# A change to a kernel

A Trainium2 kernel in Tile. Each change is traced through the code before it is run; then its result is given, and at the end why.

## The inputs

From the reference program:

~~~python
D_MODEL = 1024
BATCH = 1
SEQ = 256
DEPTH = 2
HEAD_DIM = 64
ATTN_HEADS = 8
ATTN_WIDTH = ATTN_HEADS * HEAD_DIM
GLA_HEADS = 4
GLA_DK = 64
GLA_DV = 128
GLA_K_WIDTH = GLA_HEADS * GLA_DK
GLA_V_WIDTH = GLA_HEADS * GLA_DV
GLA_GATE_RANK = 16
GLA_TAU = 16.0
GLA_CHUNK = 64
MIX_WIDTH = ATTN_WIDTH + GLA_V_WIDTH
IN_WIDTH = 3 * ATTN_WIDTH + 2 * GLA_K_WIDTH + 2 * GLA_V_WIDTH + GLA_GATE_RANK
D_FF = -(-8 * D_MODEL // (3 * 256)) * 256
ROPE_THETA = 500000.0
ROPE_DIM = HEAD_DIM // 4
DILATED_PATTERNS = ((128, 1), (512, 4), (2048, 16))
N_PATTERNS = len(DILATED_PATTERNS)
N_KEYS = DILATED_PATTERNS[0][0] // DILATED_PATTERNS[0][1] + 1
Q_BLOCK = 128
RMS_EPS = 1e-6
F32 = jnp.float32
DEPTH_2 = 1
N_HEADS_FOX = 8
N_HEADS_MOBA = 8
FOX_WIDTH = N_HEADS_FOX * HEAD_DIM
MOBA_WIDTH = N_HEADS_MOBA * HEAD_DIM
MIX_WIDTH_2 = FOX_WIDTH + MOBA_WIDTH
IN_WIDTH_2 = 3 * FOX_WIDTH + 3 * MOBA_WIDTH + N_HEADS_FOX
MOBA_BLOCK = 256
MOBA_TOPK = 3
MOBA_Q_CHUNK = 64
TOP_K = 4
def setup_inputs(seed=0):
    out = dict(first_inputs(seed))
    for name, value in second_inputs(seed + 1).items():
        if name != "x":
            out[name + "_2"] = value
    return out
def setup_inputs(seed=0):
    import zlib
    import numpy as np
    out = dict(_drawn_inputs(seed))
    spreads = {}
    factors = {'b_ada_2': 4.525,
     'g_pre_mix_2': 6.004,
     'g_post_mix_2': 5.861,
     'b_forget_2': 8.0,
     'rel_bias_2': 3.91,
     'g_pre_ffn_2': 2.726,
     'g_post_ffn_2': 8.0,
     'b_router_2': 6.478,
     'b_gate_up_2': 8.0,
     'b_down_2': 52.876}
    for name, (base, spread) in spreads.items():
        noise = np.random.default_rng([zlib.crc32(name.encode()), seed]).standard_normal(out[name].shape)
        drawn = base * np.exp(spread * noise) if base else spread * noise
        out[name] = jnp.asarray(drawn.astype(out[name].dtype))
    for name, factor in factors.items():
        out[name] = (out[name] * factor).astype(out[name].dtype)
    return out
~~~

## The kernel

This version passes the check below. Parts that the changes do not touch are left out, as marked.

~~~python
import math
from contextlib import ExitStack, contextmanager
import numpy as np
import concourse.bass as bass
import concourse.tile as tile
from concourse import mybir
F32 = mybir.dt.float32
BF16 = mybir.dt.bfloat16
F32R = mybir.dt.float32r
I32 = mybir.dt.int32
U32 = mybir.dt.uint32
AF = mybir.ActivationFunctionType
# ... lines 13 to 16 left out
P = 128
T = 256
D = 1024
KC = D // P
DFF = 2816
NF = DFF // P
NE = 32
NEG = -1e30
EPS = 1e-6
LEVELS = (128, 64, 32, 16, 8, 4, 2)
AHEAD = 2
# ... lines 28 to 34 stand in the diff
NCST = C_CAU + T
C_IOTA = P
def constants():
    c = np.zeros((P, NCST), np.float32)
    p = np.arange(P)
    half = 8
    inv = (np.float32(500000.0) ** (-(np.arange(half, dtype=np.float32) * np.float32(2.0)) / np.float32(16))).astype(np.float32)
    for t in range(2):
        ang = (p + P * t).astype(np.float32)[:, None] * inv[None, :]
        c[:, C_ROPE + 16 * t: C_ROPE + 16 * t + 8] = np.cos(ang)
        c[:, C_ROPE + 16 * t + 8: C_ROPE + 16 * t + 16] = np.sin(ang)
    dist = P + p[:, None] - np.arange(T)[None, :]
    mult = ((dist >= 0) & (dist <= 128)).astype(np.int64)
# ... lines 48 to 58 left out
    for i, n in enumerate(LEVELS):
# ... lines 60 to 64 left out
        same = (u // n) == (t // n)
# ... lines 66 to 81 left out
def kernel_body(ctx, tc, I, out, stop=None, dbg=None):
    nc = tc.nc
    V, S, G, TE = nc.vector, nc.scalar, nc.gpsimd, nc.tensor
    cpool = ctx.enter_context(tc.tile_pool(name="cpool", bufs=1))
    xpool = ctx.enter_context(tc.tile_pool(name="xpool", bufs=1))
    spool = ctx.enter_context(tc.tile_pool(name="spool", bufs=4))
# ... lines 88 to 92 left out
    order = {}
    def nm(s):
        uid[0] += 1
        return f"{s}_{uid[0]}"
    def ps():
        return psum.tile([P, 512], F32, tag="ps", name=nm("ps"))
    def wtile():
        return ring.tile([P, 2048], F32, tag="w", name=nm("w"))
    def small(n, tag, dtype=F32, bufs=4):
        return spool.tile([P, n], dtype, tag=tag, name=nm(tag), bufs=bufs)
    h = cpool.tile([P, 2, D], F32, tag="h", name="h")
    nc.sync.dma_start(h[:, 0, :], I["x"][0:P, :])
    idio = cpool.tile([P, 2 * P], F32, name="idio")
    nc.scalar.dma_start(idio, I["idio"])
    ident = idio[:, :P]
    mhalf = cpool.tile([P, 4], F32, name="mhalf")
    G.memset(mhalf, -0.5)
# ... lines 110 to 116 stand in the diff
    lastd = dram.tile([1, D], F32, name="lastd")
    homed = dram.tile([2, P, D], F32, name="homed")
    cumd = dram.tile([8, T], F32, name="cumd")
    def rstd_from(ss, width):
        n = ss.shape[1]
        r = small(4, "rstd")
        G.tensor_scalar(out=r[:, :n], in0=ss, scalar1=1.0 / width, scalar2=EPS, op0=ALU.mult, op1=ALU.add)
        G.tensor_tensor(out=r[:, :n], in0=r[:, :n], in1=mhalf[:, :n], op=ALU.pow)
        return r
    def square_sum(src, dst, scale=1.0):
        S.activation(jpool.tile([P, 512], BF16, tag="junk", name=nm("junk"))[:, :src.shape[1]], src, AF.Square, scale=scale, accum_out=dst)
    def rstd_row(halves, junk=None):
        ss, r = small(2, "ss"), small(4, "rstd")
        for i, a in enumerate(halves):
            if junk is None:
                square_sum(a, ss[:, i:i + 1], 1.0 / 32.0)
            else:
                S.activation(junk(), a, AF.Square, scale=1.0 / 32.0, accum_out=ss[:, i:i + 1])
        G.tensor_scalar(out=r[:, :1], in0=ss[:, 0:1], scalar1=ss[:, 1:2], scalar2=EPS, op0=ALU.add, op1=ALU.add)
        G.tensor_tensor(out=r[:, :1], in0=r[:, :1], in1=mhalf[:, :1], op=ALU.pow)
        return r
    def gain(row, queue=nc.scalar):
        g = npool.tile([P, D], F32, tag="gain", name=nm("gain"), bufs=3)
# ... lines 140 to 143 left out
    def normed(t, gn, dst=None, shift=None):
        xn = dst if dst is not None else npool.tile([P, D], F32, tag="xn", name=nm("xn"), bufs=3)
        if shift is not None:
            for a, b, g in zip(halves(xn), halves(h[:, t, :]), halves(gn)):
                V.tensor_tensor(out=a, in0=b, in1=g, op=ALU.mult)
        if gn is first_gain:
            ss = small(1, "ss1")
            S.activation(npool.tile([P, D], BF16, tag="mod", name=nm("junk")), h[:, t, :], AF.Square, accum_out=ss)
            r = rstd_from(ss, D)
        else:
            r = rstd_row(halves(h[:, t, :]))
        for i, a in enumerate(halves(xn)):
            if shift is not None:
                V.scalar_tensor_tensor(a, a, r[:, 0:1], halves(shift)[i], ALU.mult, ALU.add)
            else:
                order[V] = V.scalar_tensor_tensor(a, halves(h[:, t, :])[i], r[:, 0:1], halves(gn)[i], ALU.mult, ALU.mult)
        return xn
    class Split:
        def __init__(self, hi, lo):
            self.hi, self.lo = hi, lo
        def h(self, kc, tok=slice(0, T)):
            return self.hi[kc // 4][:, kc % 4, tok]
        def l(self, kc, tok=slice(0, T)):
            return self.lo[kc // 4][:, kc % 4, tok]
        def fill(self, src, groups, tok):
            for i, g in enumerate(groups):
                q = ps()
                for j in range(4):
                    TE.transpose(q[:, j * P:(j + 1) * P], src[:, (4 * i + j) * P:(4 * i + j + 1) * P], ident)
                qv = q.rearrange("p (a b) -> p a b", a=4)
                hv = self.hi[g][:, :, tok]
                order[S] = S.copy(hv, qv)
                order[V] = V.tensor_tensor(out=self.lo[g][:, :, tok], in0=qv, in1=hv.bitcast(F32), op=ALU.subtract)
# ... lines 177 to 180 left out
    def post_norm(t, banks, gp):
        r = rstd_row(banks)
        mg = npool.tile([P, D], F32, tag="xn", name=nm("mg"), bufs=3)
        for a, b, g in zip(halves(mg), banks, halves(gp)):
            V.tensor_tensor(out=a, in0=b, in1=g, op=ALU.mult)
        for a, b in zip(halves(h[:, t, :]), halves(mg)):
            V.scalar_tensor_tensor(a, b, r[:, 0:1], a, ALU.mult, ALU.add)
    class Piece:
        def __init__(self, raw, store=None):
            self.raw, self.store, self.w = raw, store, None
        def split(self):
            if self.w is None:
                if self.store is not None:
# ... lines 194 to 206 left out
        TE.matmul(o, lhsT=ah, rhs=bh, start=first, stop=False)
        TE.matmul(o, lhsT=al, rhs=bh, start=False, stop=False)
        order[TE] = TE.matmul(o, lhsT=ah, rhs=bl, start=False, stop=last)
# ... lines 210 to 225 left out
    def mm_tok(o, x, piece, k0, nk, ks, t):
        wh, wl = piece.split()
        for k in range(2):
            kc = k0 + k
# ... lines 230 to 233 left out
        for kc in range(KC):
# ... lines 235 to 237 left out
        for _ in range(n):
# ... lines 239 to 247 left out
    class First:
# ... lines 249 to 252 left out
        def load(self, parts=1):
            self.pieces = [load_tok(w, c, 0, parts) + load_tok(w, c, 4, parts) for w, c in self.at]
# ... lines 255 to 286 left out
    def gemm_feat(w, c0, x, evac, todo):
        for i in range(2):
            for j, p in enumerate(load_feat(w, c0 + 256 * i)):
# ... lines 290 to 293 left out
    class Out:
# ... lines 295 to 297 left out
        def load(self, g):
            return [(half, 4 * g + 2 * i, p) for half in range(2) for i, p in enumerate(load_tok(self.w, half * 512, 4 * g))]
        def front(self, x, todo):
            self.banks = [[ps(), ps()] for _ in range(2)]
            for half, k0, p in self.load(0):
# ... lines 303 to 305 left out
            self.back = self.load(1)
        def rear(self, x, t, ready=None):
            for i, (half, k0, p) in enumerate(self.back):
                mm_tok(self.banks[t][half], x, p, k0, KC, (0, KC - 1), t)
                if i == 1 and ready is not None:
                    ready()
    def attention(qT, kbd, v1, bias, dst):
        sa, sb, sc = [], [], []
        for u in range(4):
# ... lines 315 to 317 left out
            def scores(t=t, h0=h0, nk=nk, st=st):
                s = st["s"] = mix.tile([P, 4, T], F32, tag="s", name=nm("s"), bufs=2)
                for pr in range(2):
# ... lines 321 to 324 left out
                    V.tensor_tensor(out=s[:, 2 * pr:2 * pr + 2, :nk], in0=qv, in1=bias(t, h0 + 2 * pr, 2), op=ALU.add)
# ... lines 326 to 329 left out
                for j in range(4):
                    S.activation(s[:, j, :nk], s[:, j, :nk], AF.Exp, bias=nmx[:, j:j + 1])
            def transposes(t=t, st=st):
                s = st["s"]
                pT = st["pT"] = mix.tile([P, 2, 4, P], F32, tag="pT", name=nm("pT"), bufs=2)
                for kt in range(t + 1):
                    q = ps()
                    for j in range(4):
                        TE.transpose(q[:, j * P:(j + 1) * P], s[:, j, kt * P:(kt + 1) * P], ident)
                    (V.tensor_copy if kt else S.copy)(pT[:, kt].rearrange("p a b -> p (a b)"), q)
# ... lines 340 to 349 left out
            sa.append(scores)
            sb.append(transposes)
            sc.append(values)
        return sa, sb, sc
    def qk_transpose(src, t, dst, diag, scale):
        q = ps()
        for b in range(4):
            TE.transpose(q[:, b * P:(b + 1) * P], src[:, b * P:(b + 1) * P], ident)
        qv = q.rearrange("p (b k) -> p b k", b=4)
        if diag:
            for a in range(2):
                rows = slice(64 * a, 64 * a + 64)
                (V.tensor_copy if a else S.copy)(dst[rows, :, a, toks(t)], qv[rows])
        else:
            S.activation(dst[:, :, toks(t)], qv, AF.Copy, scale=scale)
# ... lines 365 to 372 stand in the diff
        V.tensor_tensor(out=v[:, :, 0, :], in0=a[:, :, 0, :], in1=b[:, :, 1, :], op=ALU.subtract)
        V.tensor_tensor(out=v[:, :, 1, :], in0=a[:, :, 1, :], in1=b[:, :, 0, :], op=ALU.add)
    def log_sigmoid(dst, z, shape, post):
        e = mix.tile(shape, F32, tag="pT", name=nm("lse"), bufs=2)
        V.scalar_tensor_tensor(e, z, -1.0, z, ALU.mult, ALU.min)
        S.activation(e, e, AF.Exp)
        S.activation(e, e, AF.Ln, bias=1.0)
        V.scalar_tensor_tensor(e, z, 0.0, e, ALU.min, ALU.subtract)
        V.tensor_scalar_mul(dst, e, post)
    ada = {"at": 0, "m": None}
    def ada_step():
# ... lines 384 to 394 left out
        for k in range(4):
            w, c = r[:, k * 512:(k + 1) * 512], cond[:, 4 * half + k:4 * half + k + 1]
            if half + k:
                V.scalar_tensor_tensor(m, w, c, m, ALU.mult, ALU.add)
            else:
                V.tensor_scalar(out=m, in0=w, scalar1=c, scalar2=None, op0=ALU.mult)
        if half:
# ... lines 402 to 405 left out
            if i == 5:
                q = ps()
                TE.transpose(q[0:24, :P], col, ident)
                V.tensor_tensor(out=row, in0=row, in1=q[0:24, :P], op=ALU.add)
                nc.scalar.dma_start(modd.rearrange("a (b f) -> (a b) f", f=P)[4 * g - 20:4 * g + 4], row)
    def mod_row(part, tag="xn", bufs=3):
        g = npool.tile([P, D], F32, tag=tag, name=nm("mod"), bufs=bufs)
        nc.scalar.dma_start(g, modd[part].partition_broadcast(P))
        return g
    def mixer1(lay, x, start, late, done, ready, gains):
        w = I["w_in"][lay]
        todo = []
        def tile_(shape, tag, bufs=1, dtype=F32):
            return mix.tile(shape, dtype, tag=tag, name=nm(tag), bufs=bufs)
        def f32r(tag, bufs=1, n=1024):
# ... lines 421 to 426 left out
        G.memset(kbd, 0.0)
        def rotated(o, t):
            a = tile_([P, 512], "s", 2)
            S.copy(a, o)
# ... lines 431 to 435 left out
        todo.append(start.run(x, [lambda: (f32r("big", 4), f32r("big", 4))] * 2 + [lambda: (f32r("pT", 2), f32r("pT", 2)), lambda: (f32r("A"), f32r("sr"))], late, first))
# ... lines 437 to 440 left out
        G.memset(v1[:, :, :, 64:65], 1.0)
        att = tile_([P, 2, 512], "att")
        def bias(t, h0, n):
            b = cst[:, C_DIL + (P if t == 0 else 0):C_DIL + T]
            return b.unsqueeze(1).to_broadcast([P, n, (t + 1) * P])
        sa, sb, sc = attention(qT, kbd, v1, bias, att)
# ... lines 447 to 460 left out
        gl = tile_([P, 2, T], "gl", 1, F32R)
# ... lines 462 to 590 left out
    def ffn1(lay, x, start, late, done, ready):
# ... lines 592 to 603 left out
        for b in range(2, NF // 2):
            ws = [load_feat(I[name][lay], b * 256) for name in ("w_gate", "w_up")]
# ... lines 606 to 641 left out
        order = list(range(NF - 4, NF)) + list(range(NF - 8, NF - 4))
# ... lines 643 to 649 left out
    with ExitStack() as cx:
# ... lines 651 to 654 left out
            return Split(two(xpool.tile([P, KC, T], F32R, tag="xh", name=nm("xh"))), two(xpool.tile([P, KC, T], F32R, tag="xl", name=nm("xl"))))
# ... lines 656 to 667 left out
        def early():
# ... lines 669 to 671 left out
            rb = mix.tile([P, 8], F32, tag="kx", name="rb", bufs=2)
# ... lines 673 to 699 left out
        for lay in range(2):
# ... lines 701 to 707 left out
            nxt = xT()
            done = finish(lambda g=g: g["post"], lambda g=g: g["pre"], None, nxt)
            with tc.tile_pool(name="mix", bufs=1, side="right", reuse_waits="tile") as mix:
# ... lines 711 to 724 left out
            nxt = xT()
            done = finish(lambda g=g: g["post"], lambda g=g: g["pre"], (lambda g=g: g["shift"]) if lay else None, nxt)
            with tc.tile_pool(name="ffn", bufs=1, side="right", reuse_waits="tile") as ffn:
# ... lines 728 to 731 left out
        def mixer2(x, start, late, done):
            w = I["w_in_2"]
            todo = []
            def tile_(shape, tag, bufs=1, dtype=F32):
                return mix.tile(shape, dtype, tag=tag, name=nm(tag), bufs=bufs)
# ... lines 737 to 787 left out
            ba, bb, bc = attention(qT_b, kbd_b, v1_b, bias_b, att[1])
# ... lines 789 to 806 left out
            def rear():
# ... lines 808 to 818 left out
                rest = done(1, end.banks[1])
# ... lines 820 to 842 left out
        def late_mix(late=late):
# ... lines 844 to 853 left out
            G.tensor_tensor(out=gf[:, 0:8], in0=gf[:, 0:8], in1=gf[:, 8:16], op=ALU.mult)
# ... lines 855 to 859 left out
        xm = xpool.tile([P, 2, D], F32, tag="xh", name="xm")
        xf = xpool.tile([P, KC, T], F32, tag="xl", name="xf")
        def shifted_bias():
            rc, q = g["router"], ps()
            for kc in range(KC):
                TE.matmul(q[:, :NE], lhsT=g["gf"][:, 16 + kc:17 + kc].to_broadcast([P, P]), rhs=rc[:, kc * NE:(kc + 1) * NE], start=kc == 0, stop=kc == KC - 1)
            b = rc[:, KC * NE:KC * NE + NE]
            V.tensor_tensor(out=b, in0=b, in1=q[:, :NE], op=ALU.add)
        def done(t, banks):
# ... lines 869 to 871 left out
            mg = npool.tile([P, D], F32, tag="xn", name=nm("mg"), bufs=3)
            ht, xt = halves(h[:, t, :]), halves(xm[:, t, :])
            for a, b, c in zip(halves(mg), banks, halves(g["post"])):
                order["mg"] = V.tensor_tensor(out=a, in0=b, in1=c, op=ALU.mult)
            def rest():
                for i, a in enumerate(halves(mg)):
                    V.scalar_tensor_tensor(ht[i], a, r[:, 0:1], ht[i], ALU.mult, ALU.add)
                    V.tensor_tensor(out=xt[i], in0=ht[i], in1=halves(g["pre"])[i], op=ALU.mult)
                g.setdefault("r", []).append(rstd_row(ht))
            return rest
        def columns(t):
            for c in range(0, KC, 4):
                q = ps()
                for j in range(4):
                    TE.transpose(q[:, j * P:(j + 1) * P], xm[:, t, (c + j) * P:(c + j + 1) * P], ident)
                S.copy(xf[:, c:c + 4, toks(t)], q.rearrange("p (a b) -> p a b", a=4))
        def rows(t):
            for a, b in zip(halves(xm[:, t, :]), halves(g["shift"])):
                V.scalar_tensor_tensor(a, a, g["r"][t][:, 0:1], b, ALU.mult, ALU.add)
        iot = idio[:, C_IOTA:C_IOTA + NE]
        def logits(t):
            if t == 0:
                rw = g["rw"] = npool.tile([P, 512], F32, tag="xn", name="rw", bufs=3)
                G.memset(rw[:, :P], 1.0)
                g["xt"] = [ps() for _ in range(2)]
                g["lg"] = []
            q = ps()
            for kc in range(KC):
                order[TE] = TE.matmul(q[:, :NE], lhsT=xf[:, kc, t * P:(t + 1) * P], rhs=g["router"][:, kc * NE:(kc + 1) * NE], start=kc == 0, stop=kc == KC - 1)
            g["lg"].append(q)
        def route(t):
            rw, q, br = g["rw"], g["lg"][t], g["router"][:, KC * NE:KC * NE + NE]
            sel, lg, ex = (rw[:, P + NE * (3 * t + i):P + NE * (3 * t + i + 1)] for i in range(3))
            V.scalar_tensor_tensor(lg, q[:, :NE], g["r"][t][:, 0:1], br, ALU.mult, ALU.add)
            top = spool.tile([P, 8], F32, tag="top", name=nm("top"), bufs=1)
            V.max(top, lg)
            ntop = spool.tile([P, 1], F32, tag="ntop", name=nm("ntop"), bufs=2)
            V.tensor_scalar_mul(ntop, top[:, 0:1], -1.0)
            eg = spool.tile([P, 4], F32, tag="eg", name=nm("eg"), bufs=1)
            se = spool.tile([P, 1], F32, tag="se", name=nm("se"), bufs=2)
            S.activation(eg, top[:, 0:4], AF.Exp, bias=ntop[:, 0:1], accum_out=se)
            S.activation(ex, lg, AF.Exp, bias=ntop[:, 0:1])
            ix = spool.tile([P, 8], U32, tag="ix", name=nm("ix"), bufs=1)
            V.max_index(ix, top, lg)
            ixf = spool.tile([P, 8], F32, tag="ixf", name=nm("ixf"), bufs=1)
            V.tensor_scalar_add(ixf, ix, 1.0)
            V.tensor_scalar(out=sel, in0=iot, scalar1=ixf[:, 0:1], scalar2=None, op0=ALU.is_equal)
            for j in range(1, 4):
                V.scalar_tensor_tensor(sel, iot, ixf[:, j:j + 1], sel, ALU.is_equal, ALU.add)
            g.setdefault("gates", []).append((ex, se, sel))
        def gates(t):
            ex, se, sel = g["gates"][t]
            V.reciprocal(se, se)
            V.scalar_tensor_tensor(gate[:, t, :], ex, se[:, 0:1], sel, ALU.mult, ALU.mult)
        def onehot(dst, slot0, pm, g=None):
            order[V] = V.tensor_scalar(out=dst, in0=idio[:, C_IOTA + slot0:C_IOTA + slot0 + dst.shape[1]], scalar1=pm, scalar2=g, op0=ALU.is_equal,
                            op1=ALU.bypass if g is None else ALU.mult)
# ... lines 929 to 939 stand in the diff
            ones = rw[:, :P]
            sel = [rw[:, P + 3 * NE * i:P + 3 * NE * i + NE] for i in range(2)]
            q = ps()
            if t:
                TE.matmul(q[:, :NE], lhsT=ones, rhs=sel[0], start=True, stop=False)
            TE.matmul(q[:, :NE], lhsT=tri, rhs=sel[t], start=t == 0, stop=True)
            V.scalar_tensor_tensor(posm[:, t, :], q[:, :NE], 1.0, sel[t], ALU.add, ALU.mult)
            if t:
                q = ps()
                for i in range(2):
                    TE.matmul(q[:, :NE], lhsT=ones, rhs=sel[i], start=i == 0, stop=i == 1)
                V.tensor_copy(cnt[:, :NE], q[:, :NE])
                V.tensor_reduce(out=cnt[:, NE:NE + 1], in_=q[:, :NE], axis=AX.X, op=ALU.max)
        mixb = cx.enter_context(tc.tile_pool(name="mixb", bufs=1))
        with tc.tile_pool(name="mix", bufs=1, side="right", reuse_waits="tile") as mix:
# ... lines 955 to 957 left out
        def etile():
            i = RING2[turn[0] % len(RING2)]
# ... lines 960 to 962 left out
            if i == HOME:
                return cpool.tile([P, 2048], F32, tag="h", name=nm("w2"))
            return (ring2 if i < 8 else ring3).tile([P, 2048], F32, tag=f"w{i}", name=nm("w2"))
        class Expert:
            def __init__(self, up, down, split=False, queue=nc.sync):
                self.up, self.down, self.ws, self.wd, self.split, self.queue = up, down, [], [], split, queue
            def load(self, n):
                for _ in range(n):
                    r = etile()
                    if len(self.ws) < KC:
                        self.queue.dma_start(r, self.up(len(self.ws)))
                        self.ws.append(r)
                    else:
                        k = len(self.wd)
                        if self.split and k == KC // 2 - 1:
                            for i in range(2):
                                self.queue.dma_start(r[:, i * D:(i + 1) * D], self.down(k).rearrange("(p k) f -> p k f", k=2)[:, i])
                        else:
                            self.queue.dma_start(r.rearrange("p (k f) -> p k f", k=2), self.down(k).rearrange("(p k) f -> p k f", k=2))
                        self.wd.append(r)
            def rest(self):
                self.load(KC + KC // 2 - len(self.ws) - len(self.wd))
        def expert(e):
            return Expert(lambda kc: I["w_gate_up"][e, kc * P:(kc + 1) * P, :], lambda b: I["w_down_2"][e, b * 256:(b + 1) * 256, :], e == NE - 1)
        first = expert(0)
        first.load(EARLY)
        rear()
        if stop == "mix2":
            return dump(h)
    with ExitStack() as cx:
        mo = cx.enter_context(tc.tile_pool(name="mo", bufs=2, reuse_waits="tile"))
        for t in range(2):
            nc.scalar.dma_start(homed[t], h[:, t, :])
        bb = mo.tile([P, 2, 512], F32R, name="bb", bufs=1)
        now = mo.tile([P, 6, NE], F32, name="now", bufs=1)
        qe = mo.tile([P, 2, NE], F32, name="qe", bufs=1)
# ... lines 999 to 1009 stand in the diff
            for kc in kcs:
                for b in range(2):
                    for a in range(2):
# ... lines 1013 to 1018 stand in the diff
            for b in range(2):
                TE.matmul(banks[b], lhsT=pick.rearrange("p a n -> p (a n)"), rhs=bb[:, b, :], start=False, stop=False)
# ... lines 1021 to 1033 stand in the diff
            for i in range(4):
                TE.transpose(q[:, i * P:(i + 1) * P], av[:, i // 2, i % 2, :], ident)
            aT = mo2.tile([P, 4, P], F32, tag="aT", name=nm("aT"), bufs=1)
            S.copy(aT.rearrange("p a b -> p (a b)"), q)
            qs = [ps(), ps()]
            at = [slice(64 * (b ^ j), 64 * (b ^ j) + 64) for b in range(2)]
            for f in range(KC):
                for b, q in enumerate(qs):
                    c0 = (f % 2) * D + b * 512
                    TE.matmul(q[at[b], :], lhsT=aT[:, f % 4, 64 * (f // 4):64 * (f // 4) + 64], rhs=wd[f // 2][:, c0:c0 + 512], start=f == 0, stop=f == KC - 1)
            for b, q in enumerate(qs):
                S.copy(y[0][at[b], b, :], q[at[b], :])
                V.tensor_tensor(out=y[1][at[b], b, :], in0=q[at[b], :], in1=y[0][at[b], b, :].bitcast(F32), op=ALU.subtract)
        def places():
# ... lines 1048 to 1054 stand in the diff
            return pT
# ... lines 1056 to 1062 stand in the diff
                    copy(gs[64 * i:64 * i + 64, j:j + 1], q[64 * j:64 * j + 64, j:j + 1])
            return gs
        def turned(pT, pg):
            n = pg.shape[2]
            q = ps()
            for t in range(2):
                TE.transpose(q[0:n, t * P:(t + 1) * P], pg[:, t, :], ident)
            S.copy(pT[0:n, :], q[0:n, :T])
        def sums(q, pT, y, t, b, first):
            for i in range(2):
                TE.matmul(q, lhsT=pT[:, b, toks(t)], rhs=y[i][:, b, :], start=first and i == 0, stop=i == 1)
        def combine(pT, y):
            for t in range(2):
                for b, a in enumerate(halves(acc[:, t, :])):
                    q = ps()
                    sums(q, pT, y, t, b, True)
                    V.tensor_tensor(out=a, in0=a, in1=q, op=ALU.add)
        def carry(banks, again=False):
            for t in range(2):
                for a, q in zip(halves(acc[:, t, :]), banks[t]):
                    if again:
                        TE.matmul(q, lhsT=ident, rhs=a, start=False, stop=True)
                    TE.matmul(q, lhsT=ident, rhs=a, start=True, stop=False)
        def extra_xt(slot0, pm):
            op = mo.tile([P, 2, 32], F32R, tag="opos", name=nm("opos"), bufs=1)
            for t in range(2):
                onehot(op[:, t, :], slot0, pm(t))
            xt = mo2.tile([P, KC, 32], F32, tag="aT", name=nm("oxt"), bufs=1)
            q = ps()
            for kc in range(KC):
                for t in range(2):
                    for i, part in enumerate((xmh, xml)):
                        TE.matmul(q[:, 32 * kc:32 * kc + 32], lhsT=part[:, t, kc * P:(kc + 1) * P], rhs=op[:, t, :], start=t + i == 0, stop=t + i == 2)
            S.copy(xt.rearrange("p k n -> p (k n)"), q[:, :KC * 32])
            return xt
        def extra_in(a, xt, sel, ws):
            banks = [ps()[:, :256] for _ in range(2)]
            for b in range(2):
                for i in range(4):
                    TE.matmul(banks[b][32 * i:32 * i + 32, :], lhsT=sel(i // 2).to_broadcast([P, 32]),
                              rhs=bb[:, b, 256 * (i % 2):256 * (i % 2) + 256].bitcast(F32), start=True, stop=False)
            for kc in range(KC):
                for b in range(2):
                    for i in range(4):
                        c0 = b * D + 256 * i
                        TE.matmul(banks[b][32 * i:32 * i + 32, :], lhsT=xt[:, kc, :], rhs=ws[kc][:, c0:c0 + 256], start=False, stop=kc == KC - 1)
            act(a, banks)
        def combine4(pT, y):
            for t in range(2):
                for i in range(4):
                    q, r, a = ps()[:, :256], slice(32 * i, 32 * i + 32), acc[:, t, 256 * i:256 * i + 256]
                    TE.matmul(q, lhsT=pT[r, toks(t)], rhs=y[r, :], start=True, stop=True)
                    V.tensor_tensor(out=a, in0=a, in1=q, op=ALU.add)
        def copies4(v):
            return v.unsqueeze(1).to_broadcast([P, 4, 32])
        def extra_out(a, slot0, pm, gt, wd):
            pg = mo2.tile([P, 512], F32, tag="g", name=nm("opg"), bufs=1)[:, :256].rearrange("p (a b) -> p a b", a=2)
            for t in range(2):
                V.tensor_scalar(out=pg[:, t, :].rearrange("p (a b) -> p a b", a=4), in0=copies4(idio[:, C_IOTA + slot0:C_IOTA + slot0 + 32]),
                                scalar1=pm(t), scalar2=gt(t), op0=ALU.is_equal, op1=ALU.mult)
            q = ps()
            for j in range(2):
                TE.transpose(q[:, j * P:(j + 1) * P], a.rearrange("p (n k) -> p k n", k=2)[:, j, :], ident)
            aT = mo2.tile([P, 4, P], F32, tag="aT", name=nm("oaT"), bufs=1)
            aT, oy = aT[:, :2, :], aT[:, 2:, :].rearrange("p a b -> p (a b)")
            S.copy(aT.rearrange("p a b -> p (a b)"), q[:, :256])
            oT = mo2.tile([P, T], F32, tag="oT", name=nm("oT"), bufs=1)
            turned(oT, pg)
            q = ps()[:, :256]
            for f in range(KC):
                for i in range(4):
                    c0 = (f % 2) * D + 256 * i
# ... lines 1135 to 1159 stand in the diff
            most = nc.values_load(cmax[0:1, 0:1], min_val=0, max_val=T)
            with tc.If(most > P):
                V.tensor_scalar_add(now[:, 0:2, :], posm, -128.0)
                V.tensor_copy(now[:, 2:4, :], gate)
                V.tensor_copy(now[:, 4:6, :], qe)
                with tc.For_i(0, NE, 1) as ei:
                    w = Expert(lambda kc: I["w_gate_up"][bass.ds(ei, 1), kc * P:(kc + 1) * P, :].rearrange("o p f -> (o p) f"),
                               lambda b: I["w_down_2"][bass.ds(ei, 1), b * 256:(b + 1) * 256, :].rearrange("o p f -> (o p) f"))
                    w.rest()
                    for c in range(4):
                        a1 = mo2.tile([P, 256], F32, tag="og", name=nm("og"), bufs=2)
                        extra_in(a1, extra_xt(32 * c, lambda t: now[:, t, 0:1]), lambda q: now[:, 4 + q, 0:1], w.ws)
                        extra_out(a1, 32 * c, lambda t: now[:, t, 0:1], lambda t: now[:, 2 + t, 0:1], w.wd)
                    then = mo2.tile([P, T], F32, tag="oT", name="then", bufs=1)[:, :6 * NE].rearrange("p (a e) -> p a e", a=6)
# ... lines 1174 to 1224 stand in the diff
                    ahead = places(), slot_gates(e + 1)
                if j == 0:
                    if last is not None:
                        combine(*last)
                    if e == NE // 2:
                        g4, bd = [mo.tile([P, 2, 512], F32, tag=tag, name=nm(tag), bufs=1) for tag in ("yh", "yl")]
                        g4, bd = g4[:, :, :P], bd[:, 0, :256]
                        gT = mo2.tile([P, T], F32, tag="oT", name="gT", bufs=1)
                        nc.scalar.dma_start(bd, I["b_down"])
                        for t in range(2):
                            G.tensor_copy(g4[:, t, :].rearrange("p (a b) -> p a b", a=4), copies4(gate[:, t, :]))
                        turned(gT, g4)
                        combine4(gT, bd)
                    y = [mo.tile([P, 2, 512], F32R, tag=tag, name=nm(tag), bufs=1) for tag in ("yh", "yl")]
                if e + 1 == NE:
                    fin = [[psum.tile([P, 512], F32, tag="g1", name=nm("fin")) for _ in range(2)] for _ in range(2)]
                    carry(fin)
            g2(a, w.wd, y, j)
            with tc.If(n > 64):
                extra_out(more[0], 64, pm, gt, w.wd)
                with tc.If(n > 96):
# ... lines 1246 to 1256 stand in the diff
        for t in range(2):
            for b, q in enumerate(fin[t]):
                sums(q, *last, t, b, False)
            r.append(rstd_row(fin[t], lambda: mo2.tile([P, 512], F32, tag="g", name=nm("junk"), bufs=1)))
            for a, q, g in zip(halves(acc[:, t, :]), fin[t], halves(gp2)):
                V.tensor_tensor(out=a, in0=q, in1=g, op=ALU.mult)
        for t in range(2):
            for a, b, o in zip(halves(acc[:, t, :]), halves(home[:, t, :]), halves(out[t * P:(t + 1) * P, :])):
                V.scalar_tensor_tensor(b, a, r[t][:, 0:1], b, ALU.mult, ALU.add)
                nc.sync.dma_start(o, b)
def quarters(b):
    return b.reshape(b.shape[0], 4, -1).transpose(1, 0, 2).reshape(4 * b.shape[0], -1)
def layout(inputs):
    a = {k: np.ascontiguousarray(v) for k, v in inputs.items()}
    return {
# ... lines 1272 to 1279 left out
        "w_gate_up": a["w_gate_up_2"][0], "b_gate_up": quarters(a["b_gate_up_2"][0]), "w_down_2": a["w_down_2"][0], "b_down": quarters(a["b_down_2"][0]),
    }
_OUTS = [((T, D), "float32")]
def kernel(**inputs):
# ... lines 1284 to 1291 left out
    out = nc.dram_tensor("out_0_dram", (T, D), F32, kind="ExternalOutput").ap()
# ... lines 1293 to 1296 left out
    return r.results[0]["out_0_dram"].reshape(1, T, D)
~~~

## The check

Each version is built for the chip and then run in the instruction-level simulator with its race detector on. The run must end, and the outputs must be finite and agree with the reference within bounds. A version can fail by a data race, a semaphore race, a deadlock, NaN or inf, wrong values, a read of memory that it has not written, or a refusal by the build. The simulator fills memory that was never written with NaN and refuses most reads of bytes that still belong to an earlier tile. Tile gives a tile its slot at its first write; tiles of one tag take their slots in the order in which the code first writes them, while other ready work may be reordered; a deadlock over slots is found when the kernel is built. The race detector takes semaphore waits and drains, with what follows from them, as order. Queue order serves between TensorE's matmuls and transposes, except in the row-tile case below; on another engine it does not order a compute instruction's write after an earlier compute instruction's read, whatever the distance. It also counts as data races, when nothing orders them, two engines on one PSUM bank and 32-partition quadrant, reads included; two matmuls from different row tiles of one tiling mode into one bank and quadrant; and two Pool instructions in which different Q7 cores both read or both write the same 16 partitions, the cores being counted from each operand's start partition. A wait on an engine's compute instruction covers its earlier compute instructions. Most reads of SBUF or PSUM bytes last written under another tensor's name are refused, padding included.

## Change 1, to the kernel above

~~~diff
--- before.py
+++ after.py
@@ -28,7 +28,6 @@
 HOME = 99
 RING2 = (-1, 0, 1, -1, 2, 3, 4, 5, 6, 7, -1, -1, 8, 9, 10, 11, 12, HOME)
 EARLY = 10
-MANY = 30
 C_ROPE = 0
 C_DIL = C_ROPE + 32
 C_CAU = C_DIL + T
@@ -110,7 +109,7 @@
     gate = cpool.tile([P, 2, NE], F32, name="gate")
     posm = cpool.tile([P, 2, NE], F32, name="posm")
     cnt = cpool.tile([P, NE + 1], I32, name="cnt")
-    pos = cpool.tile([P, 2, P], F32R, name="pos")
+    pos = cpool.tile([P, 2, 2 * P], F32R, name="pos")
     posf = pos.bitcast(F32)
     toep = dram.tile([P, 8, 384], F32, name="toep")
     modd = dram.tile([6, D], F32, name="modd")
@@ -365,8 +364,8 @@
     def rope(src, t):
         v = src.rearrange("p (a c) -> p a c", a=8)[:, :, :16].rearrange("p a (b c) -> p a b c", b=2)
         cs = cst[:, C_ROPE + 16 * t:C_ROPE + 16 * t + 16]
-        a = spool.tile([P, 8, 2, 8], F32, tag="ropea", name=nm("ra"), bufs=1)
-        b = spool.tile([P, 8, 2, 8], F32, tag="ropeb", name=nm("rb"), bufs=1)
+        a = mix.tile([P, 8, 2, 8], F32, tag="ropea", name=nm("ra"), bufs=1)
+        b = mix.tile([P, 8, 2, 8], F32, tag="ropeb", name=nm("rb"), bufs=1)
         ab = [P, 8, 2, 8]
         V.tensor_tensor(out=a, in0=v, in1=cs[:, 0:8].unsqueeze(1).unsqueeze(1).to_broadcast(ab), op=ALU.mult)
         V.tensor_tensor(out=b, in0=v, in1=cs[:, 8:16].unsqueeze(1).unsqueeze(1).to_broadcast(ab), op=ALU.mult)
@@ -929,11 +928,12 @@
         def spread(e, ts=(0, 1)):
             for j in range(2):
                 for t in ts:
-                    onehot(pos[:, t, 64 * j:64 * j + 64], 0, posm[:, t, e + j:e + j + 1])
+                    for i in range(2 if e else 1):
+                        onehot(pos[:, t, P * i + 64 * j:P * i + 64 * j + 64], 64 * i, posm[:, t, e + j:e + j + 1])
         def first_up(ts=(0, 1), kcs=range(KC)):
             for kc in kcs:
                 for t in ts:
-                    TE.matmul(g["xt"][kc // 4][:, P * (kc % 4):P * (kc % 4) + P], lhsT=xm[:, t, kc * P:(kc + 1) * P], rhs=posf[:, t, :],
+                    TE.matmul(g["xt"][kc // 4][:, P * (kc % 4):P * (kc % 4) + P], lhsT=xm[:, t, kc * P:(kc + 1) * P], rhs=posf[:, t, :P],
                               start=kc % 4 + t == 0, stop=kc % 4 + t == 4)
         def slots(t):
             rw, tri = g["rw"], g["router"][:, KC * NE + NE:]
@@ -999,11 +999,6 @@
         xmh = mo.tile([P, 2, D], F32R, name="xmh", bufs=1)
         xml = xpool.tile([P, 2, D], F32R, tag="xl", name="xml")
         mo2 = cx.enter_context(tc.tile_pool(name="mo2", bufs=2, reuse_waits="tile"))
-        ball = mo.tile([P, 2, 512], F32, tag="yh", name="ball", bufs=1)
-        for i in range(2):
-            nc.sync.dma_start(ball[64 * i:64 * i + 64], I["b_gate_up"].rearrange("(b r) f -> r b f", b=2))
-        S.copy(bb, ball)
-        V.tensor_sub(bb[64:], ball[64:], bb[64:].bitcast(F32))
         V.tensor_tensor(out=qe.rearrange("p a e -> p (a e)"), in0=ident[:, :64], in1=ident[:, 64:], op=ALU.add)
         ring3 = cx.enter_context(tc.tile_pool(name="ring3", bufs=1, reuse_waits="tile"))
         def g1(banks, xt, ws, kcs):
@@ -1013,6 +1008,12 @@
                         c0 = b * D + a * 512
                         order[TE] = TE.matmul(banks[b][64 * a:64 * a + 64, :], lhsT=xt[:, kc, :], rhs=ws[kc][:, c0:c0 + 512], start=kc == 0, stop=kc == KC - 1)
         ARMS = [mybir.EngineType.PE, mybir.EngineType.Activation, mybir.EngineType.DVE]
+        def load_bias():
+            ball = mo.tile([P, 2, 512], F32, tag="yh", name="ball", bufs=1)
+            for i in range(2):
+                nc.sync.dma_start(ball[64 * i:64 * i + 64], I["b_gate_up"].rearrange("(b r) f -> r b f", b=2))
+            S.copy(bb, ball)
+            V.tensor_sub(bb[64:], ball[64:], bb[64:].bitcast(F32))
         def bias(banks, e):
             pick = mo.tile([P, 2, 64], F32R, tag="pick", name=nm("pick"), bufs=1)
             order[G] = G.tensor_copy(pick, qe[:, :, e:e + 1].to_broadcast([P, 2, 64]))
@@ -1021,13 +1022,13 @@
         def act(a, banks, gs=None):
             gl, ln = banks
             V.tensor_scalar(out=a, in0=gl, scalar1=7.0, scalar2=None, op0=ALU.min)
-            S.activation(gl, a, AF.Sigmoid, scale=1.702)
+            order[S] = S.activation(gl, a, AF.Sigmoid, scale=1.702)
             V.tensor_scalar(out=ln, in0=ln, scalar1=7.0, scalar2=-7.0, op0=ALU.min, op1=ALU.max)
             if gs is None:
                 V.tensor_tensor(out=a, in0=a, in1=gl, op=ALU.mult)
             else:
                 V.scalar_tensor_tensor(a, a, gs, gl, ALU.mult, ALU.mult)
-            V.scalar_tensor_tensor(a, ln, 1.0, a, ALU.add, ALU.mult)
+            order[V] = V.scalar_tensor_tensor(a, ln, 1.0, a, ALU.add, ALU.mult)
         def g2(a, wd, y, j):
             q = ps()
             av = a.rearrange("p (b n k) -> p b k n", b=2, k=2)
@@ -1048,7 +1049,7 @@
             pT = mo2.tile([P, 2, T], F32R, tag="pT", name=nm("pT"), bufs=2)
             q = ps()
             for t in range(2):
-                TE.transpose(q[:, t * P:(t + 1) * P], posf[:, t, :], ident)
+                TE.transpose(q[:, t * P:(t + 1) * P], posf[:, t, :P], ident)
             S.copy(pT[:, 0, :], q[:, :T])
             S.copy(pT[0:64, 1, :], q[64:128, :T])
             V.tensor_copy(pT[64:128, 1, :], q[0:64, :T])
@@ -1056,7 +1057,7 @@
         def slot_gates(e):
             q = ps()
             for t in range(2):
-                TE.matmul(q[:, 0:2], lhsT=posf[:, t, :], rhs=gate[:, t, e:e + 2], start=t == 0, stop=t == 1)
+                TE.matmul(q[:, 0:2], lhsT=posf[:, t, :P], rhs=gate[:, t, e:e + 2], start=t == 0, stop=t == 1)
             gs = mo2.tile([P, 2], F32, tag="gs", name=nm("gs"), bufs=2)
             for j in range(2):
                 for i, copy in enumerate((S.copy, V.tensor_copy)):
@@ -1135,25 +1136,34 @@
                     TE.matmul(q[32 * i:32 * i + 32, :], lhsT=aT[:, f % 2, 32 * (f // 2):32 * (f // 2) + 32], rhs=wd[f // 2][:, c0:c0 + 256], start=f == 0, stop=f == KC - 1)
             S.copy(oy, q)
             combine4(oT, oy)
-        def gathered(banks):
-            xt = mo.tile([P, KC, P], F32, tag="xt", name=nm("xt"), bufs=1)
+        def pick_up(banks=None):
+            n = 2 if banks is None else 4
+            if banks is None:
+                banks = [ps() for _ in range(4)]
+                for kc in range(KC):
+                    for t in range(2):
+                        for i, part in enumerate((xmh, xml)):
+                            TE.matmul(banks[kc // 2][:, T * (kc % 2):T * (kc % 2) + T], lhsT=part[:, t, kc * P:(kc + 1) * P], rhs=pos[:, t, :],
+                                      start=kc % 2 + t + i == 0, stop=kc % 2 + t + i == 3)
+            x = mo.tile([P, KC, T], F32, tag="xt", name=nm("xt"), bufs=1)
             for i, q in enumerate(banks):
-                order.setdefault("up", []).append((V.tensor_copy if i % 2 else S.copy)(xt[:, 4 * i:4 * i + 4, :].rearrange("p a b -> p (a b)"), q))
-            return xt
-        def pick_up():
-            banks = [ps() for _ in range(2)]
-            for kc in range(KC):
-                for t in range(2):
-                    for i, part in enumerate((xmh, xml)):
-                        TE.matmul(banks[kc // 4][:, P * (kc % 4):P * (kc % 4) + P], lhsT=part[:, t, kc * P:(kc + 1) * P], rhs=pos[:, t, :],
-                                  start=kc % 4 + t + i == 0, stop=kc % 4 + t + i == 5)
-            return gathered(banks)
+                (V.tensor_copy if i % 2 else S.copy)(x[:, n * i:n * i + n, :512 // n], q.rearrange("p (a b) -> p a b", a=n))
+            return x
         def begin(e, w):
             banks = [psum.tile([P, 512], F32, tag="g1", name=nm("g1")) for _ in range(2)]
             xe = xt[:, :, 64 * (e % 2):64 * (e % 2) + 64]
             g1(banks, xe, w.ws, range(AHEAD))
-            bias(banks, e)
-            return w, banks, xe
+            if e:
+                bias(banks, e)
+            return w, banks, xe, xt[:, :, P + 64 * (e % 2):P + 64 * (e % 2) + 64]
+        def count(e):
+            ne = spool.tile([1, 1], I32, tag="ne", name=nm("ne"), bufs=2)
+            if e > 1:
+                with tc.issue_after(order[G].ins):
+                    G.tensor_copy(ne, cnt[0:1, e:e + 1])
+            else:
+                G.tensor_copy(ne, cnt[0:1, e:e + 1])
+            return nc.values_load(ne[0:1, 0:1], engines=ARMS, min_val=0, max_val=T)
         def many():
             cmax = spool.tile([1, 1], I32, tag="ne", name="cmax", bufs=2)
             V.tensor_copy(cmax, cnt[0:1, NE:NE + 1])
@@ -1174,51 +1184,55 @@
                     V.tensor_copy(then[:, :, :NE - 1], now[:, :, 1:])
                     V.tensor_copy(now[:, :, :NE - 1], then[:, :, :NE - 1])
             turn[0] -= KC + KC // 2
-        xt = gathered(g["xt"])
+        xt = pick_up(g["xt"])
         dense.close()
         psum = ctx.enter_context(tc.tile_pool(name="psum2", bufs=4, space=PSUM))
         first.rest()
         nxt = begin(0, first)
         with tc.issue_after(order[TE].ins):
             ahead = places(), slot_gates(0)
-        with tc.issue_after(order["up"][0].ins), tc.issue_after(order["up"][1].ins):
-            for t in range(2):
-                S.copy(xmh[:, t, :], xm[:, t, :])
-                V.tensor_sub(xml[:, t, :], xm[:, t, :], xmh[:, t, :].bitcast(F32))
-        acc = xpool.tile([P, 2, D], F32, tag="xh", name="acc")
-        G.memset(acc, 0.0)
+        n = count(0)
         y = last = None
         for e in range(NE):
             j = e % 2
-            w, banks, xe = nxt
+            w, banks, xe, xs = nxt
             if j == 0:
                 pT, gs = ahead
             if j and e + 1 < NE:
                 spread(e + 1)
             g1(banks, xe, w.ws, range(AHEAD, KC))
             through = order[TE].ins
-            ne = spool.tile([1, 1], I32, tag="ne", name=nm("ne"), bufs=2)
-            with tc.issue_after(order[G].ins):
-                G.tensor_copy(ne, cnt[0:1, e:e + 1])
-            n = nc.values_load(ne[0:1, 0:1], engines=ARMS, min_val=0, max_val=T)
             if e + 1 < NE:
                 nw = expert(e + 1)
-                nw.load(len(RING2) - KC - KC // 2 if e + 1 == MANY else KC + KC // 2)
+                nw.rest()
+            if e == 0:
+                load_bias()
+                bias(banks, 0)
             a = mo2.tile([P, 512], F32, tag="g", name=nm("g"), bufs=1)
             act(a, banks, gs[:, j:j + 1])
+            if e == 0:
+                with tc.issue_after(order[S].ins), tc.issue_after(order[V].ins):
+                    for t in range(2):
+                        S.copy(xmh[:, t, :], xm[:, t, :])
+                        V.tensor_sub(xml[:, t, :], xm[:, t, :], xmh[:, t, :].bitcast(F32))
+                acc = xpool.tile([P, 2, D], F32, tag="xh", name="acc")
+                G.memset(acc, 0.0)
             more = [mo2.tile([P, 256], F32, tag="og", name=nm("og"), bufs=2) for _ in range(2)]
             pm, gt = (lambda t: posm[:, t, e:e + 1]), (lambda t: gate[:, t, e:e + 1])
             sel = lambda q: qe[:, q, e:e + 1]
             with tc.If(n > 64):
-                extra_in(more[0], extra_xt(64, pm), sel, w.ws)
+                extra_in(more[0], xs[:, :, 0:32] if e > 1 else extra_xt(64, pm), sel, w.ws)
                 with tc.If(n > 96):
-                    extra_in(more[1], extra_xt(96, pm), sel, w.ws)
+                    extra_in(more[1], xs[:, :, 32:64] if e > 1 else extra_xt(96, pm), sel, w.ws)
             if e + 1 == NE:
-                gp2 = mo.tile([P, D], F32, tag="xt", name="gp2", bufs=1)
+                gp2 = mo.tile([P, 2 * D], F32, tag="xt", name="gp2", bufs=1)[:, :D]
                 nc.scalar.dma_start(gp2, lastd[0].partition_broadcast(P))
                 home = etile().rearrange("p (t d) -> p t d", t=2)
                 for t in range(2):
                     nc.sync.dma_start(home[:, t, :], homed[t])
+                many()
+            if e + 1 < NE:
+                after = count(e + 1)
             with tc.issue_after(through):
                 if j and e + 1 < NE:
                     xt = pick_up()
@@ -1246,11 +1260,9 @@
                     extra_out(more[1], 96, pm, gt, w.wd)
                 if e + 1 == NE:
                     carry(fin, True)
-            if e + 1 == MANY:
-                many()
-                nw.rest()
             if e + 1 < NE:
                 nxt = begin(e + 1, nw)
+                n = after
             if j:
                 last = pT, y
         r = []
~~~

### Trace

1. The hunks, in order.
 - `MANY = 30` goes.
 - `pos` grows from [P, 2, 128] to [P, 2, 256] F32R (1 KiB to 2 KiB a partition, `cpool`).
 - `ropea`/`ropeb` (512 B each) move from `spool` to `mix`.
 - `spread` also writes columns 128–255 when `e` is nonzero; `first_up`, `places` and `slot_gates` read `posf[:, t, :P]`.
 - The `ball`/`bb` load becomes `load_bias()`, tag "yh".
 - `act` records `order[S]` and `order[V]`.
 - `gathered` and `pick_up` merge: four "ps" banks, and `xt` doubles to [P, 8, 256] (8 KiB).
 - `begin` skips the bias for e = 0 and also returns `xs`; `count(e)` loads `n` one expert ahead.
 - The `xmh`/`xml` split and `acc` move into e = 0.
 - `extra_in` reads `xs` for e > 1.
 - `gp2` becomes [P, 2048] under tag "xt".
 - `many()` moves from the end of trip e = 29 to the middle of trip e = 31.

2. `spread`. For e = 0 only `pos[:, t, 0:128]` is written, and the readers at that point take `:P`. For e = 2, i = 1, j = 1 the columns are 192–255 with `slot0` 64, so the iota read is `idio[:, 192:256]`, the last column of a 256-wide tile. The full-width reader is `pick_up()`, first called at e = 1 after `spread(2)`. All 256 columns are written by then.

3. `pick_up(g["xt"])` has n = 4: `x[:, 4i:4i+4, :128]` against a [P, 4, 128] view of a bank. Columns 128–255 of the first `xt` stay unwritten. Does anyone read them? `xs[:, :, 0:32] if e > 1 else extra_xt(64, pm)` reads them only from e = 2, when `xt` is the second tile. That closes it.

4. `pick_up()` with no banks has n = 2. Bank `kc // 2` receives column blocks 0 and 256; the start flag falls on kc even, t = 0, i = 0 only. The block for odd kc has no start and finds cleared bits, so it overwrites, then adds: the first of the two idioms for a shared bank in the Trainium skill (PSUM). It takes four "ps" tiles at once. `psum2` has bufs = 4, so all four slots are needed. Their copies wait for the old `xt`, whose readers (`g1` and the `extra_in` of e) come earlier in the code. No cycle there.

5. Bias of e = 0. `g1` reaches `stop=kc == KC - 1`, then `bias` adds with `start=False, stop=False`. The Trainium skill (PSUM) states that `last_mm` behaves as 0x0 and bits stay set, so the sum is gl + bias. `act` follows it in code and depends on it. The value is right.

6. `load_bias` issues on `nc.sync` after `nw.rest()`. Expert 1 takes ring indices 12–17 and 0–5; the latter six wait for expert 0's `ws[0..5]`, which the e = 0 `extra_in` reads, and that `extra_in` needs `bb`. Can the ball DMA sit behind the waiting loads? Its own slot "yh" is free, so it is ready work while the others wait on slots, and it may go ahead. `y` under "yh" is written later in the code than `ball`. Not a certain cycle.

7. `count`. `order[G]` is needed only for e > 1, and the bias of e = 0 and of e = 1 has set it by then. The call at the end of trip e reads `cnt[0:1, e+1:e+2]`, up to column 31. `ne` has two buffers. Closed.

8. `xmh`/`xml`/`acc` at e = 0. The `extra_xt` of e = 0 reads `xmh` after these lines in code. `acc` takes tag "xh" from `xm`, whose last readers are the copies just above it. Closed.

9. Ring accounting of the moved `many()`. At e = 31, 384 etiles have been taken; 384 mod 18 = 6, so `home` is index 6. The loop's twelve are indices 7–17 and 0. Expert 31 holds 12–17, 0, 1 as `ws` and 2–5 as `wd`. The overlap is `ws[0..6]` only, last read by the `extra_in` before `many()`. `wd`, still needed, is not among them. The large tiles fit; what the -1 entries map to is left out.

10. Small tiles of the moved `many()`. At e = 31, in code order: `a = mo2.tile(... tag="g", bufs=1)` with `act(a, ...)`; `more = [mo2.tile([P, 256], F32, tag="og", ..., bufs=2) for _ in range(2)]`; `extra_in(more[0], ...)` and, nested, `extra_in(more[1], ...)`, whose `act` is their first write; then `many()`; then `g2(a, w.wd, y, j)`; then `extra_out(more[0], 64, ...)` and `extra_out(more[1], 96, ...)`. In the previous version `many()` stood after both `extra_out` calls of e = 29.

11. Is an "og" slot free inside `many()`? `a1 = mo2.tile([P, 256], F32, tag="og", ..., bufs=2)` is first written by its `extra_in`. Both slots belong to `more[0]` and `more[1]`; the If bodies are scheduled whatever `n` turns out to be. A slot returns only after the last reader, `extra_out(more[0], ...)`, later in the code.

12. Could that `extra_out` be scheduled ahead of `many()`? Each `extra_out` ends in `combine4(oT, oy)`, which does `acc[...] = acc[...] + q`. The one after `many()` reads the `acc` that the loop's `combine4` writes, so it depends on the loop. It also takes "ps" tiles first written after the loop's "ps" tiles. So `a1` waits on `more[0]`, which waits on `extra_out`, which waits on `many()`, which holds `a1`. This is a closed cycle.

13. Does "g" have the same trouble? The loop's `extra_out` makes `pg` with tag "g", bufs = 1, held by `a` until the transposes in `g2`. Those write a "ps" tile that comes after the loop's "ps" tiles in code order, so `g2` cannot slip ahead of the If. This is a second, independent cycle.

14. Remaining places. `gp2` [P, 2048] takes "xt" after `xs` is last read by the If above it; equal size, fine. The `rope` tiles name `mix`, as `attention` does. The total growth in the expert phase is about 4 KiB (`xt` +4, `pos` +1, `spool` −1); the pools' totals cannot be formed from the printed lines.

15. Weighing. The space growth is only possible trouble, and the late bias computes the right sum. The two slot cycles of steps 12 and 13 are fixed by tag counts and code order, independent of data, since the build schedules the If bodies even when `most > P` is false at run time. The forecast is that the build reports a deadlock over the "og" or "g" slots when it reaches `many()` in the trip e = 31.

Verdict before the run: it deadlocks (chance of passing: 6 in 100).

### Result

The version deadlocked.

~~~text
DeadlockException: Deadlock detected!
Tile og_3471_22706 (needed by I-22666, BassTileConditionalBlock from kernel.py::1171) is waiting for a slot of tag 'og' of pool 'mo2' (bufs=2); all of that tag's slots are held by og_3452_22483, og_3453_22484.
If the tiles on a line above must be live at the same time, raise bufs= for their tag or give some of them another tag.
  line 1305, in kernel: with tile.TileContext(nc) as tc:
~~~

## Trying a fix

Steps 10 to 12 found it: og_3471_22706 is `a1` of the loop in `many()`, and og_3452_22483 and og_3453_22484 are `more`, whose two slots return only after `extra_out`. Calling `many()` after it also cures step 13's "g", but needs another `carry(fin, True)`.

~~~diff
--- before.py
+++ after.py
@@ -1184,4 +1184,5 @@
                     V.tensor_copy(then[:, :, :NE - 1], now[:, :, 1:])
                     V.tensor_copy(now[:, :, :NE - 1], then[:, :, :NE - 1])
+                carry(fin, True)
             turn[0] -= KC + KC // 2
         xt = pick_up(g["xt"])
@@ -1231,5 +1232,4 @@
                 for t in range(2):
                     nc.sync.dma_start(home[:, t, :], homed[t])
-                many()
             if e + 1 < NE:
                 after = count(e + 1)
@@ -1264,4 +1264,6 @@
                 nxt = begin(e + 1, nw)
                 n = after
+            else:
+                many()
             if j:
                 last = pT, y
~~~

At the end of trip 31 `a`, both `more` tiles and the weights of expert 31 have had their last readers, so "og", "g" and the twelve ring slots can return. `fin` holds the four "g1" slots, while the loop takes only "ps". The added `carry` restarts `fin` from the `acc` that the loop leaves. The remaining risk is a fault elsewhere in the change that the deadlock hid, above all a race at e = 0; a pass is likelier. Chance of passing: 77 in 100.

The patched version stopped with an error in the simulator.

~~~text
RuntimeError: I-8147: start=False matmul into g1_1488_8053 outside an open accumulation group in that PSUM bank (none started, already stopped, or the data belongs to another group): missing start=True?
~~~

### A second try, on top of the first

The first fault is gone: the build passed, and another fault that the deadlock hid now shows. The message refuses I-8147, a `start=False` matmul into g1_1488_8053, because no accumulation group is open there. In the loop `g1(banks, xe, w.ws, range(AHEAD, KC))` ends with `stop=kc == KC - 1`, which closes the group. For e = 0 the change then calls `bias(banks, 0)`, whose matmuls have `start=False, stop=False`; for later experts `begin` puts the bias before the closing matmuls. Step 5 judged only the sum. The bias of e = 0 has to land inside the group: holding back row kc = KC - 1 until after it keeps the bias late and every flag as it is. The printed flags of `pick_up` and `carry` show no such slip.

~~~diff
--- before.py
+++ after.py
@@ -1202,5 +1202,5 @@
             if j and e + 1 < NE:
                 spread(e + 1)
-            g1(banks, xe, w.ws, range(AHEAD, KC))
+            g1(banks, xe, w.ws, range(AHEAD, KC if e else KC - 1))
             through = order[TE].ins
             if e + 1 < NE:
@@ -1210,4 +1210,5 @@
                 load_bias()
                 bias(banks, 0)
+                g1(banks, xe, w.ws, range(KC - 1, KC))
             a = mo2.tile([P, 512], F32, tag="g", name=nm("g"), bufs=1)
             act(a, banks, gs[:, j:j + 1])
~~~

For e = 0 the order becomes kc 0 to 6, the bias, then kc 7 with the stop, as later experts have the bias inside the group. The held row keeps only `ws[7]` longer, and expert 1 waits for `ws[0]` to `ws[5]`, already held by `extra_in`, so no new cycle follows. The run stopped early, so a race or a wrong value in later trips may still show; a pass remains likelier. Chance of passing: 79 in 100.

The patched version passed the check.

The run confirms the patched version in the check (it was not run on a chip): with the first patch the deadlock is gone, with the second the refusal. The second meets a rule of the simulator: by the PSUM flags that step 5 follows, a chip would add the late bias rightly without it. The printed result does not show whether `most > P` held, so the loop of `many()` and the `carry` added after it may not have been executed. Given up is `many()` in the middle of trip e = 31: it now follows the last `extra_out`, and `fin` may be carried once more. By the flags, another place for the bias of e = 0, not run, is before the whole second `g1` call.

## Why change 1 failed

The rule that decides the case stands behind the first message: when all of its tag's slots are held, a tile waits until a holder has had its last use, so that use must not depend on the waiter. Before the change, `many()` ran after both `extra_out` calls of its trip, and that placement protected its loop.

The second rule is the simulator's, as its message puts it: a `start=False` matmul like those of `bias` here needs an open accumulation group in its bank. The bias inside `begin` met it for e = 0 as well.

On a chip. The build stops while the instructions are being ordered, so no program exists and nothing reaches a chip.

The trace in hindsight. Steps 10 to 12 decided the forecast, and they hold. The message confirms the full slots and the waiter, in tag, pool and bufs=2; the order of the release is read from the code. Step 7 misplaces one line: `after = count(e + 1)` stands in the middle of trip e, before `with tc.issue_after(through):`, and not at its end; nothing in the forecast depends on it.

Step 5 follows the PSUM flags as the chip treats them and passes over the check: the simulator refuses the late bias after the stop. The deadlock hid this, so the verdict did not turn on it.

Step 13's second cycle, over tag "g" with bufs=1, is not named in the message and was not run alone; in the patched version `many()` comes after the last reader of `a`. The doubt of step 6 is settled by the build, which found no cycle over `ball` in the patched version. Step 8's order at e = 0 passed the check there too. Steps 6 and 9, and both tries where they speak of ring slots or of `ws[0]` to `ws[5]`, rested on left-out lines for the -1 ring entries, and step 14 could form no pool total; the patched version was built with both as they are.

To carry over. When a block that allocates tiles is moved between the first write and the last use of other tiles, count the slots of each shared tag at the new place. Check whether the use that frees a slot must itself wait for the moved block. When a matmul without a start, like those of `bias` here, is moved, check that it still falls between its group's start and its stop, as the simulator requires of it.
